# A change to a kernel

A Trainium2 kernel in Tile for eight cores. Each change is traced through the code before it is run; then its result is given, and at the end why.

## The inputs

From the reference program:

~~~python
D_MODEL = 2048
BATCH = 1
SEQ = 512
DEPTH = 1
HEAD_DIM = 128
N_HEADS = D_MODEL // HEAD_DIM
N_HEADS_A = N_HEADS // 2
N_HEADS_B = N_HEADS - N_HEADS_A
WIDTH_A = N_HEADS_A * HEAD_DIM
WIDTH_B = N_HEADS_B * HEAD_DIM
DIL_CONFIGS = ((128, 1), (512, 4), (2048, 16))
DIL_BLOCK = 128
NSA_KV_GROUPS = 2
NSA_HPG = N_HEADS_B // NSA_KV_GROUPS
KV_WIDTH_B = NSA_KV_GROUPS * HEAD_DIM
CMP_BLOCK = 32
CMP_STRIDE = 16
CMP_HIDDEN = 2 * HEAD_DIM
SEL_BLOCK = 64
SEL_TOP_N = 16
SEL_FORCED_LOCAL = 2
SEL_Q_CHUNK = 64
FORCE_BONUS = 1.0e3
WIN_SIZE = 512
WIN_BLOCK = 128
N_GATES = 3
FFN_HIDDEN = -(-(8 * D_MODEL) // (3 * 256)) * 256
RMS_EPS = 1e-6
NEG_INF = -1e30
COL_SIZES = (WIDTH_A, WIDTH_A, WIDTH_A,
             WIDTH_B,
             KV_WIDTH_B, KV_WIDTH_B,
             KV_WIDTH_B, KV_WIDTH_B,
             KV_WIDTH_B, KV_WIDTH_B,
             N_HEADS_B * N_GATES)
P_IN = sum(COL_SIZES)
kernel_name = "hybrid_dilated_nsa_swiglu_block"
def setup_float32(seed: int = 0) -> dict:
    key = jax.random.key(0)
    ks = jax.random.split(key, 20)
    f32 = jnp.float32
    nrm = lambda k, shape, fan_in: jax.random.normal(k, shape, f32) * (fan_in ** -0.5)
    gain = lambda k, shape: 1.0 + 0.02 * jax.random.normal(k, shape, f32)
    return {
        "x": jax.random.normal(ks[0], (BATCH, SEQ, D_MODEL), f32),
        "norm1_g": gain(ks[1], (DEPTH, D_MODEL)),
        "w_in": nrm(ks[2], (DEPTH, D_MODEL, P_IN), D_MODEL),
        "cmp_pe_k": 0.1 * jax.random.normal(ks[3], (DEPTH, CMP_BLOCK, HEAD_DIM), f32),
        "cmp_w1_k": nrm(ks[4], (DEPTH, CMP_BLOCK * HEAD_DIM, CMP_HIDDEN), CMP_BLOCK * HEAD_DIM),
        "cmp_w2_k": nrm(ks[5], (DEPTH, CMP_HIDDEN, HEAD_DIM), CMP_HIDDEN),
        "cmp_pe_v": 0.1 * jax.random.normal(ks[6], (DEPTH, CMP_BLOCK, HEAD_DIM), f32),
        "cmp_w1_v": nrm(ks[7], (DEPTH, CMP_BLOCK * HEAD_DIM, CMP_HIDDEN), CMP_BLOCK * HEAD_DIM),
        "cmp_w2_v": nrm(ks[8], (DEPTH, CMP_HIDDEN, HEAD_DIM), CMP_HIDDEN),
        "grp_norm_a": gain(ks[9], (DEPTH, WIDTH_A)),
        "grp_norm_b": gain(ks[10], (DEPTH, WIDTH_B)),
        "w_out": nrm(ks[11], (DEPTH, WIDTH_A + WIDTH_B, D_MODEL), WIDTH_A + WIDTH_B),
        "norm2_g": gain(ks[12], (DEPTH, D_MODEL)),
        "w_gate": nrm(ks[13], (DEPTH, D_MODEL, FFN_HIDDEN), D_MODEL),
        "w_up": nrm(ks[14], (DEPTH, D_MODEL, FFN_HIDDEN), D_MODEL),
        "w_down": nrm(ks[15], (DEPTH, FFN_HIDDEN, D_MODEL), FFN_HIDDEN),
        "final_g": gain(ks[16], (D_MODEL,)),
    }
def setup_float32(seed=0):
    import zlib
    import numpy as np
    out = dict(_drawn_inputs(seed))
    spreads = {}
    factors = {'norm1_g': 2.71,
     'cmp_pe_k': 8.0,
     'grp_norm_a': 15.389,
     'grp_norm_b': 15.802,
     'norm2_g': 5.2,
     'final_g': 8.433,
     'cmp_pe_v': 3.109}
    for name, (base, spread) in spreads.items():
        noise = np.random.default_rng([zlib.crc32(name.encode()), seed]).standard_normal(out[name].shape)
        drawn = base * np.exp(spread * noise) if base else spread * noise
        out[name] = __import__('jax').numpy.asarray(drawn.astype(out[name].dtype))
    for name, factor in factors.items():
        out[name] = (out[name] * factor).astype(out[name].dtype)
    return out
def setup_inputs():
    return {k: jnp.asarray(v).astype(jnp.bfloat16) for k, v in setup_float32(0).items()}
~~~

## The kernel

This version passes the check below. Lines that stand in the diff are not repeated here, as marked.

~~~python
import numpy as np
import concourse.bass as bass
from concourse import mybir
from concourse.libnrt import (
    PhysicalAddress,
    get_dma_mask_from_physical,
    logical_to_physical_core_id,
)
BF = mybir.dt.bfloat16
F32 = mybir.dt.float32
ACTF = mybir.ActivationFunctionType
ALU = mybir.AluOpType
AX = mybir.AxisListType
S, D, HD = 512, 2048, 128
FF = 5632
FC = FF // 8
NODE = 128
NEG = -1e30
EPS = 1e-6
SCALE = 1.0 / float(np.sqrt(128.0))
C8 = ("core_a", "core_b", "hbm")
def input_shard_spec():
    return {
        "w_gate": (None, None, C8),
        "w_up": (None, None, C8),
        "w_down": (None, C8, None),
        "w_out": (None, None, C8),
        "norm2_g": (None, C8),
        "grp_norm_a": (None, C8),
        "grp_norm_b": (None, C8),
    }
def _tables():
    i = np.arange(1, 17, dtype=np.float64)
    slopes = np.exp2(-8.0 * i / 16).astype(np.float32).astype(np.float64)
    sa, sb = slopes[0::2], slopes[1::2]
    p = np.arange(128)[:, None]
    j = np.arange(512)[None, :]
    d = p + 384 - j
    mult = ((d >= 0) & (d <= 128)).astype(int) + ((d >= 0) & (d % 4 == 0)) + ((d >= 0) & (d % 16 == 0))
    lnm = np.where(mult > 0, np.log(np.maximum(mult, 1)), 0.0)
    t = np.arange(512).reshape(4, 128).T[:, :, None]
    c = np.arange(31)[None, None, :]
    rel = t - (16 * c + 31)
    out = np.zeros((8, 128, 1024 + 124), np.float32)
    for r in range(8):
        out[r, :, 0:512] = np.where(mult > 0, -sa[r] * d + lnm, NEG)
        out[r, :, 512:1024] = np.where(d >= 0, -sb[r] * d, NEG)
        out[r, :, 1024:] = np.where(rel >= 0, -sb[r] * rel, NEG).reshape(128, 124)
    return out
def _group_plan(node_parity):
    phys_of = [logical_to_physical_core_id(lg, node_parity, trn_type="TRN2") for lg in range(NODE)]
    progs = {}
    for lg, ps in enumerate(phys_of):
        first = lg - lg % 4
        taken, writes = 0, []
        for pd in phys_of[first : first + 4]:
            free = get_dma_mask_from_physical(ps, pd) & ~taken
            mine = [e for e in range(16) if free >> e & 1][:4]
            assert len(mine) == 4
            eng = sum(1 << e for e in mine)
            taken |= eng
            writes.append((pd, eng))
        progs[ps] = (lg % 8, writes)
    return progs
def _group_send(tc, cc, sem, pieces_of_rank):
    plans = {}
    for arm in tc.SwitchCoreId([mybir.EngineType.Pool], n=4 * NODE):
        par = arm.node_id_4 & 1
        if par not in plans:
            plans[par] = _group_plan(par)
        rank, writes = plans[par][arm.pa.phys]
        trs = []
        for pd, eng in writes:
            pa = PhysicalAddress.from_phys(pd)
            pieces = [
                ([src], [bass.Dst(dst, rid=pa.rid, pnc=pa.pnc, write_sem=sem.sem)])
                for src, dst in pieces_of_rank(rank)
            ]
            trs.append(bass.RemoteDMATransfer(dma_engine_mask=eng, pieces=pieces))
        cc.remote_dma_fused(trs)
def kernel(tc, ins, outs):
    nc = tc.nc
    out = outs[0]
    pid = nc.partition_id()
    r4 = pid % 4
    G8 = [list(range(8))]
    v, s, g, te = nc.vector, nc.scalar, nc.gpsimd, nc.tensor
    tabs_d = nc.inline_tensor(_tables(), "biastabs")
    ident_d = nc.inline_tensor(np.eye(128, dtype=np.float32), "ident32")
    bo = np.kron(np.eye(16), np.ones((8, 8))).astype(np.float32)
    blk_d = nc.inline_tensor(bo, "blockones")
    with (
# ... lines 93 to 99 stand in the diff
        T = lambda name, shape, dt=BF: cst.tile(shape, dt, name=name)
        O = lambda name, shape, off, dt=BF: ovl.tile(shape, dt, name=name, offset=off)
        xt = [O(f"xt{i}", [128, D], 40960 + 4096 * i) for i in range(4)]
        ident = T("ident", [128, 128], F32)
        identb = T("identb", [128, 128])
        ones32 = T("ones32", [128, 128], F32)
        vecs = T("vecs", [128, 128])
# ... lines 107 to 113 stand in the diff
        wdn = O("wdn", [128, 6, D], 0)
        xown = T("xown", [128, 4, 256])
        gf = T("gf", [128, 256])
        blk = T("blk", [128, 128], F32)
# ... lines 118 to 168 stand in the diff
        v.memset(mhalf[:], -0.5)
        onesb = T("onesb", [128, 4])
        v.memset(onesb[:], 0.0)
        v.memset(onesb[:, 0:1], 1.0)
        v.memset(onesb[:, 3:4], 1.0)
        sel16 = T("sel16", [16, 2])
        v.tensor_copy(sel16[:, :], ident[0:16, 0:16].rearrange("p (r a) -> p a r", a=2)[:, :, 0])
        for r in range(1, 8):
            v.tensor_tensor(sel16[:], sel16[:], ident[0:16, 2 * r : 2 * r + 2], op=ALU.add)
        vps = ptp.tile([128, 1024], BF, tag="tp")
# ... lines 179 to 195 stand in the diff
            def bcast(dst, src, **kw):
                sem = take()
                dst = dst[:, :] if dst in fall else dst[:]
                n = cc.remote_dma_broadcast_einops(dst, src, remote_sem=sem, **kw)
                cc.wait_inc(sem, n, acquire=[dst])
            def rsqrt_cols(dst, src, mul, n):
                tmp = wk.tile([128, 8], F32, tag="rsq")
                v.tensor_scalar(tmp[:, 0:n], src, mul, EPS, op0=ALU.mult, op1=ALU.add)
                g.tensor_tensor(dst, tmp[:, 0:n], mhalf[:, 0:n], op=ALU.pow)
            def bcast_cols(dst, cols, n):
                ps = ptp.tile([128, 512], F32, tag="tp")
                for i in range(n):
                    dg = wk.tile([128, 128], F32, tag="dg32")
                    v.tensor_scalar(dg[:], ident[:], cols[:, i : i + 1], None, op0=ALU.mult)
                    te.matmul(ps[:, 128 * i : 128 * i + 128], ones32[:], dg[:], start=True, stop=True)
                v.tensor_copy(dst, ps[:, 0 : 128 * n])
            xT = O("xT", [128, 16, S], 24576)
            ssq = T("ssq", [128, 4], F32)
            rstd = T("rstd", [128, 4], F32)
            rbc = T("rbc", [128, S], F32)
            junk = O("junk", [128, D], 65536)
            junk2 = T("junk2", [128, 256])
            kvT = T("kvT", [128, S])
            kaT, qaT, qbT = T("kaT", [128, S]), T("qaT", [128, S]), T("qbT", [128, S])
# ... lines 220 to 226 stand in the diff
                        ps = ptp.tile([128, 8, 128], BF, tag="tp")
                        for j in range(8):
                            k = 8 * q + j
                            te.transpose(ps[:, j, :], xt[i][:, 128 * k : 128 * k + 128], identb[:])
                        v.tensor_tensor(
                            xT[:, 8 * q : 8 * q + 8, 128 * i : 128 * i + 128],
                            ps[:],
                            vc[:, 8 * q : 8 * q + 8].unsqueeze(2).to_broadcast([128, 8, 128]),
# ... lines 235 to 251 stand in the diff
                        te.matmul(ps[:, 0:195], xT[:, k, 128 * i : 128 * i + 128], wt[:, k, 0:195], start=k == 0, stop=k == 15)
                    rc = rstd[:, i : i + 1]
                    s.activation(vsw[:, i, :], ps[:, 128:192], ACTF.Copy, scale=rc)
                    s.activation(vA[:, i, :], ps[:, 0:128], ACTF.Copy, scale=rc)
                    gx = wk.tile([128, 3], F32, tag="gx")
                    v.tensor_scalar(gx[:], ps[:, 192:195], rc, 0.5, op0=ALU.mult, op1=ALU.mult)
# ... lines 258 to 325 stand in the diff
                dg = wk.tile([128, 128], BF, tag="dgb")
                if gate is None:
                    v.tensor_scalar(dg[:], identb[:], ri[:], None, op0=ALU.mult)
# ... lines 329 to 337 stand in the diff
                pt = ptp.tile([128, 512], F32, tag="tp")
# ... lines 339 to 383 stand in the diff
            def out_half(h):
                for ii in range(2):
                    i = 2 * h + ii
                    cs = slice(128 * ii, 128 * ii + 128)
                    pss = pac.tile([128, 512], F32, tag="acc")
                    te.matmul(pss[:, 0:2], ssall[h][:, cs], sel16[:], start=True, stop=True)
                    ro = wk.tile([128, 2], F32, tag="ro")
                    rsqrt_cols(ro[:], pss[:, 0:2], 1.0 / 1024, 2)
                    pab = []
                    for a in range(2):
                        ps = pmm.tile([128, 512], F32, tag="mm")
                        for r in range(8):
                            te.matmul(ps[:, 0:256], oall[h][:, r, a, cs], wo[:, 8 * a + r, :], start=r == 0, stop=r == 7)
                        pab.append(ps)
                    hh = hres[:, i, :]
                    v.scalar_tensor_tensor(hh, pab[0][:, 0:256], ro[:, 0:1], xown[:, i, :], op0=ALU.mult, op1=ALU.add)
                    v.scalar_tensor_tensor(hh, pab[1][:, 0:256], ro[:, 1:2], hh, op0=ALU.mult, op1=ALU.add)
                    s.activation(junk2[:], hh, ACTF.Square, accum_out=s2send[h][:, ii : ii + 1])
                    hb = wk.tile([128, 256], BF, tag="hb")
                    v.tensor_copy(hb[:], hh)
                    pt = ptp.tile([128, 1024], BF, tag="tp")
                    for j in range(2):
                        te.transpose(pt[:, 128 * j : 128 * j + 128], hb[:, 128 * j : 128 * j + 128], identb[:])
                        v.tensor_scalar(hsend[h][:, j, cs], pt[:, 128 * j : 128 * j + 128], vc[:, 16 + j : 17 + j], None, op0=ALU.mult)
                bcast(hall[h], hsend[h][:], repeat="R p a f -> S p R a f")
                bcast(s2all[h], s2send[h][:], repeat="R p a -> S p R a")
            actT = O("actT", [128, 6, S], 57344)
            def ffn_half(h):
                hs = slice(256 * h, 256 * h + 256)
                s2 = wk.tile([128, 2], F32, tag="s2")
                v.tensor_reduce(s2[:], s2all[h][:].rearrange("p r a -> p a r"), axis=AX.X, op=ALU.add)
                r2 = wk.tile([128, 2], F32, tag="r2")
                rsqrt_cols(r2[:], s2[:], 1.0 / D, 2)
                rb = O(f"rb{h}", [128, 256], 69632 + 1024 * h, F32)
                bcast_cols(rb[:], r2, 2)
                def proj(c0):
                    ps = pmm.tile([128, 512], F32, tag="mm")
# ... lines 421 to 444 stand in the diff
                    ps = pmm.tile([128, 512], F32, tag="mm")
                    for k in range(6):
                        kk = 128 if k < 5 else 64
                        te.matmul(
                            ps[:], actT[0:kk, k, 128 * i : 128 * i + 128], wdn[0:kk, k, 512 * c : 512 * c + 512],
                            start=k == 0, stop=k == 5,
                        )
                    if c % 2:
                        s.copy(pb[:, 512 * c : 512 * c + 512], ps[:])
                    else:
                        v.tensor_copy(pb[:, 512 * c : 512 * c + 512], ps[:])
# ... lines 456 to 462 stand in the diff
                s.activation(junk2[:], ps[:, 0:256], ACTF.Square, accum_out=sq[:])
                p1 = pac.tile([128, 512], F32, tag="acc")
# ... lines 465 to 482 stand in the diff
~~~

## The check

Each version is built for the chip and then run in the instruction-level simulator with its race detector on. The run must end, and the outputs must be finite and agree with the reference within bounds. A version can fail by a data race, a semaphore race, a deadlock, NaN or inf, wrong values, a read of memory that it has not written, or a refusal by the build. The simulator fills memory that was never written with NaN and refuses most reads of bytes that still belong to an earlier tile. Tile gives a tile its slot at its first write; tiles of one tag take their slots in the order in which the code first writes them, while other ready work may be reordered; a deadlock over slots is found when the kernel is built. The race detector takes semaphore waits and drains, with what follows from them, as order. Queue order serves between TensorE's matmuls and transposes, except in the row-tile case below; on another engine it does not order a compute instruction's write after an earlier compute instruction's read, whatever the distance. It also counts as data races, when nothing orders them, two engines on one PSUM bank and 32-partition quadrant, reads included; two matmuls from different row tiles of one tiling mode into one bank and quadrant; and two Pool instructions in which different Q7 cores both read or both write the same 16 partitions, the cores being counted from each operand's start partition. A wait on an engine's compute instruction covers its earlier compute instructions. Most reads of SBUF or PSUM bytes last written under another tensor's name are refused, padding included.

## Change 1, to the kernel above

~~~diff
--- before.py
+++ after.py
@@ -93,7 +93,8 @@
         tc.sbuf_pool(name="cst", bufs=1) as cst,
         tc.sbuf_pool(name="ovl", bufs=1) as ovl,
         tc.sbuf_pool(name="wk", bufs=3) as wk,
-        tc.psum_pool(name="pmm", bufs=4) as pmm,
+        tc.psum_pool(name="pmm", bufs=2) as pmm,
+        tc.psum_pool(name="psc", bufs=2) as psc,
         tc.psum_pool(name="ptp", bufs=2) as ptp,
         tc.psum_pool(name="pac", bufs=2) as pac,
     ):
@@ -107,7 +108,7 @@
         wd = O("wd", [128, 16, 512], 0)
         wt = O("wt", [128, 16, 196], 16384)
         tabs = T("tabs", [128, 1148], F32)
-        w1k, w1v = O("w1k", [128, 32, 64], 57344), O("w1v", [128, 32, 64], 61440)
+        w1k, w1v = O("w1k", [128, 8, 256], 57344), O("w1v", [128, 8, 256], 61440)
         w2k, w2v = T("w2k", [128, 2, 128]), T("w2v", [128, 2, 128])
         wo = T("wo", [128, 16, 256])
         wgu = [O("wgu0", [128, 4, 2 * FC], 40960)] + [T(f"wgu{i}", [128, 4, 2 * FC]) for i in range(1, 4)]
@@ -118,51 +119,63 @@
         x2 = ins["x"][0]
         w_in = ins["w_in"][0].rearrange("(k p) c -> p k c", p=128)
         sy = nc.sync
+        flow = []
+        def ld(dst, src, depth=3):
+            inst = sy.dma_start(out=dst, in_=src)
+            if len(flow) >= depth:
+                tc.add_manual_dep(
+                    inst.ins,
+                    flow[-depth].ins.name,
+                    mybir.DependencyInfo(mybir.DependencyClass.Sync, mybir.DependencyReason.DATA),
+                    reason="bounded prefetch queue",
+                )
+            flow.append(inst)
         def wcol(dst, off, n):
-            sy.dma_start(out=dst, in_=w_in[:, :, bass.ds(off, n)])
-        sy.dma_start(out=xt[0][:], in_=x2[0:128, :])
+            ld(dst, w_in[:, :, bass.ds(off, n)])
+        ld(xt[0][:], x2[0:128, :])
         s.dma_start(out=ident[:], in_=ident_d[:, :])
-        sy.dma_start(out=xt[1][:], in_=x2[128:256, :])
         g.memset(vecs[:], 0.0)
         s.dma_start(out=vecs[0:16, :], in_=ins["norm1_g"][0].rearrange("(k p) -> k p", p=128))
-        s.dma_start(out=vecs[16:18, :], in_=ins["norm2_g"][0].rearrange("(k p) -> k p", p=128))
-        s.dma_start(out=vecs[18:19, :], in_=ins["grp_norm_a"][0:1, :])
-        s.dma_start(out=vecs[19:20, :], in_=ins["grp_norm_b"][0:1, :])
-        s.dma_start(out=vecs[32:64, :], in_=ins["cmp_pe_k"][0])
-        s.dma_start(out=vecs[64:96, :], in_=ins["cmp_pe_v"][0])
-        for t, off in enumerate((4096, 4352, 4608, 5120)):
-            wcol(wd[:, :, 32 * t : 32 * t + 32], pid * 32 + off, 32)
-        sy.dma_start(out=xt[2][:], in_=x2[256:384, :])
-        sy.dma_start(out=xt[3][:], in_=x2[384:512, :])
-        wcol(wt[:, :, 128:160], pid * 32 + 4864, 32)
-        wcol(wt[:, :, 160:192], pid * 32 + 5376, 32)
+        ld(xt[1][:], x2[128:256, :])
+        g.dma_start(out=vecs[16:18, :], in_=ins["norm2_g"][0].rearrange("(k p) -> k p", p=128))
+        g.dma_start(out=vecs[18:19, :], in_=ins["grp_norm_a"][0:1, :])
+        g.dma_start(out=vecs[19:20, :], in_=ins["grp_norm_b"][0:1, :])
+        g.dma_start(out=vecs[32:64, :], in_=ins["cmp_pe_k"][0])
+        g.dma_start(out=vecs[64:96, :], in_=ins["cmp_pe_v"][0])
+        hi3 = (r4 + 1) // 4
+        g128 = (pid // 4) * 128
+        wcol(wd[:, :, 0:128], r4 * 256 + hi3 * 256 + g128 + 4096, 128)
+        ld(xt[2][:], x2[256:384, :])
+        ld(xt[3][:], x2[384:512, :])
+        r2 = r4 // 2
+        wcol(wt[:, :, 128:192], r2 * 384 + r4 * 64 + g128 + 4864, 64)
         wcol(wt[:, :, 192:195], pid * 3 + 5632, 3)
         wcol(wt[:, :, 0:128], pid * 128 + 2048, 128)
         wcol(wd[:, :, 128:256], pid * 128 + 1024, 128)
         wcol(wd[:, :, 256:384], pid * 128, 128)
+        ld(tabs[:], tabs_d[bass.ds(pid, 1), :, :].squeeze(0))
         wcol(wd[:, :, 384:512], pid * 128 + 3072, 128)
-        sy.dma_start(out=tabs[:], in_=tabs_d[bass.ds(pid, 1), :, :].squeeze(0))
         for w1, nm in ((w1k, "cmp_w1_k"), (w1v, "cmp_w1_v")):
-            sy.dma_start(out=w1[:], in_=ins[nm][0].rearrange("(l p) c -> p l c", p=128)[:, :, bass.ds(r4 * 64, 64)])
+            ld(w1[:], ins[nm][0].rearrange("(l p) c -> p l c", p=128)[:, bass.ds(r4 * 8, 8), :])
         for w2, nm in ((w2k, "cmp_w2_k"), (w2v, "cmp_w2_v")):
-            sy.dma_start(out=w2[:], in_=ins[nm][0].rearrange("(j p) c -> p j c", p=128))
-        for i in range(4):
-            sy.dma_start(out=xown[:, i, :], in_=x2[128 * i : 128 * i + 128, bass.ds(pid * 256, 256)])
-        sy.dma_start(out=wo[:], in_=ins["w_out"][0].rearrange("(k p) c -> p k c", p=128))
+            ld(w2[:], ins[nm][0].rearrange("(j p) c -> p j c", p=128))
+        wov = ins["w_out"][0].rearrange("(k p) c -> p k c", p=128)
+        for k in (0, 8):
+            ld(wo[:, k : k + 8, :], wov[:, k : k + 8, :], 2)
+        ld(xown[:], x2.rearrange("(i p) c -> p i c", p=128)[:, :, bass.ds(pid * 256, 256)], 2)
         wgv = ins["w_gate"][0].rearrange("(k p) c -> p k c", p=128)
         wuv = ins["w_up"][0].rearrange("(k p) c -> p k c", p=128)
         for k in range(0, 16, 4):
-            sy.dma_start(out=wgu[k // 4][:, :, 0:704], in_=wgv[:, k : k + 4, :])
-            sy.dma_start(out=wgu[k // 4][:, :, 704:768], in_=wuv[:, k : k + 4, 640:704])
-            sy.dma_start(out=wgu[k // 4][:, :, 768:1408], in_=wuv[:, k : k + 4, 0:640])
-        sy.dma_start(out=blk[:], in_=blk_d[:, :])
+            ld(wgu[k // 4][:, :, 0:704], wgv[:, k : k + 4, :], 2)
+            ld(wgu[k // 4][:, :, 704:768], wuv[:, k : k + 4, 640:704], 2)
+            ld(wgu[k // 4][:, :, 768:1408], wuv[:, k : k + 4, 0:640], 2)
+        ld(blk[:], blk_d[:, :], 2)
         gfv = ins["final_g"].rearrange("(f n) -> f n", f=8)
-        for t in range(16):
-            g.dma_start(out=gf[8 * t : 8 * t + 8, :], in_=gfv)
+        ld(gf[:].rearrange("(t f) n -> t f n", f=8), gfv.unsqueeze(0).to_broadcast([16, 8, 256]), 2)
         wdv = ins["w_down"][0]
         for j in range(5):
-            sy.dma_start(out=wdn[:, j, :], in_=wdv[128 * j : 128 * j + 128, :])
-        sy.dma_start(out=wdn[0:64, 5, :], in_=wdv[640:704, :])
+            ld(wdn[:, j, :], wdv[128 * j : 128 * j + 128, :], 2)
+        ld(wdn[0:64, 5, :], wdv[640:704, :], 2)
         v.tensor_copy(identb[:], ident[:])
         v.memset(ones32[:], 1.0)
         mhalf = T("mhalf", [128, 8], F32)
@@ -179,17 +192,18 @@
         te.transpose(vps[:, 0:128], vecs[:], identb[:])
         vc = T("vc", [128, 128], F32)
         v.tensor_copy(vc[:], vps[:, 0:128])
-        kT = [T(f"kT{t}", [128, S]) for t in range(4)]
+        kT = [T(f"kT{t}", [128, 528]) for t in range(4)]
         vS, vW = T("vS", [128, 4, 128]), T("vW", [128, 4, 128])
-        hkr, hvr = T("hkr", [128, 2, 32]), T("hvr", [128, 2, 32])
+        NB = (15, 16)
+        hpr = [T(f"hpr{h}", [128, 4, 4 * NB[h]], F32) for h in range(2)]
         oall = [T(f"oall{h}", [128, 8, 2, 256]) for h in range(2)]
         ssall = [T(f"ssall{h}", [16, 256]) for h in range(2)]
         hall = [T(f"hall{h}", [128, 8, 2, 256]) for h in range(2)]
         s2all = [T(f"s2all{h}", [128, 8, 2], F32) for h in range(2)]
         prec = [T(f"prec{t}", [128, 8, 256]) for t in range(4)]
         fall = [nc.dram_tensor(f"fall{t}", [1024, 256], BF) for t in range(4)]
-        shared = kT + [vS, vW, hkr, hvr] + oall + ssall + hall + s2all + prec + fall
-        with tc.collective(replica_groups=G8, shared_outs=[b[:, :] if b in fall else b[:] for b in shared], sems=19) as cc:
+        shared = kT + [vS, vW] + hpr + oall + ssall + hall + s2all + prec + fall
+        with tc.collective(replica_groups=G8, shared_outs=[b[:, :] if b in fall else b[:] for b in shared], sems=20) as cc:
             sems = list(cc.sems)
             def take():
                 return sems.pop(0)
@@ -220,7 +234,7 @@
             vA = T("vA", [128, 4, 128])
             vsw = T("vsw", [128, 4, 64])
             gates = T("gates", [128, 4, 3], F32)
-            def in_half(h):
+            def in_norm(h):
                 for i in (2 * h, 2 * h + 1):
                     s.activation(junk[:], xt[i][:], ACTF.Square, accum_out=ssq[:, i : i + 1])
                     for q in range(2):
@@ -235,17 +249,17 @@
                             op=ALU.mult,
                         )
                 rsqrt_cols(rstd[:, 2 * h : 2 * h + 2], ssq[:, 2 * h : 2 * h + 2], 1.0 / D, 2)
+                bcast_cols(rbc[:, 256 * h : 256 * h + 256], rstd[:, 2 * h : 2 * h + 2], 2)
+            def dmaj(h, j, dst, scl):
                 hs = slice(256 * h, 256 * h + 256)
-                bcast_cols(rbc[:, hs], rstd[:, 2 * h : 2 * h + 2], 2)
-                def dmaj(j, dst, scl):
-                    ps = pmm.tile([128, 512], F32, tag="mm")
-                    for k in range(16):
-                        te.matmul(ps[:, 0:256], wd[:, k, 128 * j : 128 * j + 128], xT[:, k, hs], start=k == 0, stop=k == 15)
-                    if scl is None:
-                        v.tensor_tensor(dst[:, hs], ps[:, 0:256], rbc[:, hs], op=ALU.mult)
-                    else:
-                        v.scalar_tensor_tensor(dst[:, hs], ps[:, 0:256], scl, rbc[:, hs], op0=ALU.mult, op1=ALU.mult)
-                dmaj(0, kvT, None)
+                ps = pmm.tile([128, 512], F32, tag="mm")
+                for k in range(16):
+                    te.matmul(ps[:, 0:256], wd[:, k, 128 * j : 128 * j + 128], xT[:, k, hs], start=k == 0, stop=k == 15)
+                if scl is None:
+                    v.tensor_tensor(dst[:, hs], ps[:, 0:256], rbc[:, hs], op=ALU.mult)
+                else:
+                    v.scalar_tensor_tensor(dst[:, hs], ps[:, 0:256], scl, rbc[:, hs], op0=ALU.mult, op1=ALU.mult)
+            def tok(h):
                 for i in (2 * h, 2 * h + 1):
                     ps = pmm.tile([128, 512], F32, tag="mm")
                     for k in range(16):
@@ -258,68 +272,70 @@
                     gt = wk.tile([128, 3], F32, tag="gt")
                     s.activation(gt[:], gx[:], ACTF.Tanh)
                     v.tensor_scalar(gates[:, i, :], gt[:], 0.5, 0.5, op0=ALU.mult, op1=ALU.add)
+            def send_kv(h):
+                hs = slice(256 * h, 256 * h + 256)
                 sem = take()
                 def pieces(rank):
                     r = rank % 4
-                    pc = [(kvT[32 * t : 32 * t + 32, hs], kT[t][32 * r : 32 * r + 32, hs]) for t in range(4)]
+                    pc = [(kvT[:, hs], kT[r][:, hs])]
+                    dst = (vS, vW)[r // 2]
+                    c = 64 * (r % 2)
                     for i in (2 * h, 2 * h + 1):
-                        for t, dst in enumerate((vS, vW)):
-                            pc.append((vsw[:, i, 32 * t : 32 * t + 32], dst[:, i, 32 * r : 32 * r + 32]))
+                        pc.append((vsw[:, i, :], dst[:, i, c : c + 64]))
                     return pc
                 _group_send(tc, cc, sem, pieces)
-                cc.wait_inc(sem, 16, acquire=[t[:, hs] for t in kT] + [t[:, 2 * h : 2 * h + 2, :] for t in (vS, vW)])
-                dmaj(1, kaT, None)
-                dmaj(2, qaT, SCALE)
-                dmaj(3, qbT, SCALE)
-            in_half(0)
-            in_half(1)
+                cc.wait_inc(
+                    sem, 16, acquire=[t[:, hs] for t in kT] + [t[:, 2 * h : 2 * h + 2, :] for t in (vS, vW)], expected_ns=2500
+                )
             kcmp = T("kcmp", [128, 31])
-            vcmp = T("vcmp", [31, 128])
-            hk, hv = T("hk", [64, 32]), T("hv", [64, 32])
-            v.memset(hk[:], 0.0)
-            v.memset(hv[:], 0.0)
-            for t, (w1, hh) in enumerate(((w1k, hk), (w1v, hv))):
-                kp = O(f"kp{t}", [128, 32, 31], 69632 + 2048 * t)
-                c0 = 32 + 32 * t
-                for l0 in (0, 16):
-                    src = kT[t][:, l0 : l0 + 496].rearrange("p (c l) -> p l c", l=16)
-                    v.tensor_tensor(
-                        kp[:, l0 : l0 + 16, :], src,
-                        vc[:, c0 + l0 : c0 + l0 + 16].unsqueeze(2).to_broadcast([128, 16, 31]), op=ALU.add,
-                    )
+            vcmp = [T("vcmp0", [15, 128]), T("vcmp1", [31, 128])]
+            hh = T("hh", [128, 2, 2, 31])
+            def compress(h):
+                nb, c0 = NB[h], 15 * h
+                kp = O(f"kp{h}", [128, 2, 8, 16], 69632 + 512 * h)
                 ps = pac.tile([128, 512], F32, tag="acc")
-                for l in range(32):
-                    te.matmul(ps[0:64, 0:31], w1[:, l, :], kp[:, l, :], start=l == 0, stop=l == 31)
-                th = wk.tile([64, 31], F32, tag="th")
-                s.activation(th[:], ps[0:64, 0:31], ACTF.Tanh, scale=0.5)
-                v.tensor_scalar(th[:], th[:], 0.5, 0.5, op0=ALU.mult, op1=ALU.add)
-                v.tensor_tensor(hh[:, 0:31], ps[0:64, 0:31], th[:], op=ALU.mult)
-            sem = take()
-            def hpieces(rank):
-                r = rank % 4
-                o = 64 * (r % 2)
-                return [(hk[:], hkr[o : o + 64, r // 2, :]), (hv[:], hvr[o : o + 64, r // 2, :])]
-            _group_send(tc, cc, sem, hpieces)
-            cc.wait_inc(sem, 16, acquire=[hkr[:], hvr[:]])
-            ps = pac.tile([128, 512], F32, tag="acc")
-            for j in range(2):
-                te.matmul(ps[:, 0:31], w2k[:, j, :], hkr[:, j, 0:31], start=j == 0, stop=j == 1)
-            s.copy(kcmp[:], ps[:, 0:31])
-            ps = pac.tile([128, 512], F32, tag="acc")
-            for j in range(2):
-                te.matmul(ps[0:31, 0:128], hvr[:, j, 0:31], w2v[:, j, :], start=j == 0, stop=j == 1)
-            s.copy(vcmp[:], ps[0:31, 0:128])
-            def soft(sps, n, tab, gate, clampmax):
+                for t, w1 in enumerate((w1k, w1v)):
+                    src = kT[t][:, bass.ds(r4 * 8 + 16 * c0, 16 * nb)].rearrange("p (c l) -> p l c", l=16)[:, 0:8, :]
+                    pe = vc[:, bass.ds(r4 * 8 + 32 + 32 * t, 8)].unsqueeze(2).to_broadcast([128, 8, nb])
+                    v.tensor_tensor(kp[:, t, :, 0:nb], src, pe, op=ALU.add)
+                    for j in range(2):
+                        o = (2 * t + j) * nb
+                        for l in range(8):
+                            te.matmul(
+                                ps[:, o : o + nb], w1[:, l, 128 * j : 128 * j + 128], kp[:, t, l, 0:nb], start=l == 0, stop=l == 7
+                            )
+                hs = O(f"hs{h}", [128, 4 * nb], 70656 + 256 * h, F32)
+                v.tensor_copy(hs[:], ps[:, 0 : 4 * nb])
+                sem = take()
+                _group_send(tc, cc, sem, lambda rank: [(hs[:], hpr[h][:, rank % 4, :])])
+                cc.wait_inc(sem, 16, acquire=[hpr[h][:]], expected_ns=2500)
+                hx = wk.tile([128, 64], F32, tag="hx")
+                v.tensor_reduce(hx[:, 0 : 4 * nb], hpr[h][:].rearrange("p r f -> p f r"), axis=AX.X, op=ALU.add)
+                th = wk.tile([128, 64], F32, tag="th")
+                s.activation(th[:, 0 : 4 * nb], hx[:, 0 : 4 * nb], ACTF.Tanh, scale=0.5)
+                v.tensor_scalar(th[:, 0 : 4 * nb], th[:, 0 : 4 * nb], 0.5, 0.5, op0=ALU.mult, op1=ALU.add)
+                v.tensor_tensor(
+                    hh[:, :, :, c0 : c0 + nb],
+                    hx[:, 0 : 4 * nb].rearrange("p (t j c) -> p t j c", t=2, j=2),
+                    th[:, 0 : 4 * nb].rearrange("p (t j c) -> p t j c", t=2, j=2),
+                    op=ALU.mult,
+                )
+                ps = pac.tile([128, 512], F32, tag="acc")
+                for j in range(2):
+                    te.matmul(ps[:, 0:nb], w2k[:, j, :], hh[:, 0, j, c0 : c0 + nb], start=j == 0, stop=j == 1)
+                n = c0 + nb
+                for j in range(2):
+                    te.matmul(ps[0:n, 128:256], hh[:, 1, j, 0:n], w2v[:, j, :], start=j == 0, stop=j == 1)
+                s.copy(kcmp[:, c0 : c0 + nb], ps[:, 0:nb])
+                s.copy(vcmp[h][:], ps[0:n, 128:256])
+            def soft(sps, n, tab, gate, floor):
                 sb = wk.tile([128, 512], F32, tag="sb")
-                v.tensor_tensor(sb[:, 0:n], sps, tab, op=ALU.add)
                 nm = wk.tile([128, 1], F32, tag="nm")
-                v.tensor_reduce(nm[:], sb[:, 0:n], axis=AX.X, op=ALU.max, negate=True)
-                if clampmax:
-                    v.tensor_scalar(nm[:], nm[:], 1e20, None, op0=ALU.min)
+                v.tensor_tensor_reduce(sb[:, 0:n], sps, tab, -1.0, 1e20 if floor else 3e38, ALU.add, ALU.min, nm[:])
                 pb = wk.tile([128, 512], BF, tag="pb")
                 rs = wk.tile([128, 1], F32, tag="rs")
-                s.activation(pb[:, 0:n], sb[:, 0:n], ACTF.Exp, bias=nm[:], accum_out=rs[:])
-                if clampmax:
+                s.activation(pb[:, 0:n], sb[:, 0:n], ACTF.Exp, bias=nm[:], scale=-1.0, accum_out=rs[:])
+                if floor:
                     v.tensor_scalar(rs[:], rs[:], 1e-30, None, op0=ALU.max)
                 ri = wk.tile([128, 1], F32, tag="ri")
                 v.reciprocal(ri[:], rs[:])
@@ -329,9 +345,9 @@
                 else:
                     v.tensor_scalar(dg[:], identb[:], ri[:], gate, op0=ALU.mult, op1=ALU.mult)
                 return pb, dg
-            def attn(i, qT, kTt, tab0, gate, vf, ops, first, last, ev):
+            def attn(i, qT, kTt, tab0, gate, vf, ops, first, last):
                 n = 128 * (i + 1)
-                sps = pmm.tile([128, 512], F32, tag="mm")
+                sps = psc.tile([128, 512], F32, tag="sc")
                 te.matmul(sps[:, 0:n], qT[:, 128 * i : 128 * i + 128], kTt[:, 0:n], start=True, stop=True)
                 t0 = tab0 + 384 - 128 * i
                 pb, dg = soft(sps[:, 0:n], n, tabs[:, t0 : t0 + n], gate, False)
@@ -339,45 +355,47 @@
                 for kb in range(i + 1):
                     te.matmul(pt[:, 128 * kb : 128 * kb + 128], pb[:, 128 * kb : 128 * kb + 128], dg[:], start=True, stop=True)
                 ptb = wk.tile([128, 512], BF, tag="ptb")
-                if ev:
-                    s.copy(ptb[:, 0:n], pt[:, 0:n])
-                else:
-                    v.tensor_copy(ptb[:, 0:n], pt[:, 0:n])
+                s.copy(ptb[:, 0:n], pt[:, 0:n])
                 for kb in range(i + 1):
                     te.matmul(ops, vf(kb), ptb[:, 128 * kb : 128 * kb + 128], start=first and kb == 0, stop=last and kb == i)
             def attn_cmp(i, ops):
-                sps = pmm.tile([128, 512], F32, tag="mm")
-                te.matmul(sps[:, 0:31], qbT[:, 128 * i : 128 * i + 128], kcmp[:], start=True, stop=True)
-                pb, dg = soft(sps[:, 0:31], 31, tabs[:, 1024 + 31 * i : 1055 + 31 * i], gates[:, i, 0:1], True)
+                nb = 15 if i < 2 else 31
+                sps = psc.tile([128, 512], F32, tag="sc")
+                te.matmul(sps[:, 0:nb], qbT[:, 128 * i : 128 * i + 128], kcmp[:, 0:nb], start=True, stop=True)
+                pb, dg = soft(sps[:, 0:nb], nb, tabs[:, 1024 + 31 * i : 1024 + 31 * i + nb], gates[:, i, 0:1], True)
                 pt = ptp.tile([128, 512], F32, tag="tp")
-                te.matmul(pt[0:31, 0:128], pb[:, 0:31], dg[:], start=True, stop=True)
+                te.matmul(pt[0:nb, 0:128], pb[:, 0:nb], dg[:], start=True, stop=True)
                 ptb = wk.tile([128, 512], BF, tag="ptb")
-                v.tensor_copy(ptb[0:31, 0:128], pt[0:31, 0:128])
-                te.matmul(ops, vcmp[:], ptb[0:31, 0:128], start=False, stop=True)
+                v.tensor_copy(ptb[0:nb, 0:128], pt[0:nb, 0:128])
+                te.matmul(ops, vcmp[i // 2][:], ptb[0:nb, 0:128], start=False, stop=True)
             hres = O("hres", [128, 4, 256], 65536, F32)
             osend = [O(f"osend{h}", [128, 2, 256], 52224 + 1024 * h) for h in range(2)]
             sssend = [T(f"sssend{h}", [2, 256]) for h in range(2)]
             hsend = [O(f"hsend{h}", [128, 2, 256], 54272 + 1024 * h) for h in range(2)]
             s2send = [T(f"s2send{h}", [128, 2], F32) for h in range(2)]
-            def attn_half(h):
-                osq = [wk.tile([128, 256], BF, tag="osq", name=f"osq{h}{a}") for a in range(2)]
+            osq = [[O(f"osq{h}{a}", [128, 256], 56320 + 512 * a) for a in range(2)] for h in range(2)]
+            def evac_o(h, ii, a, o):
+                cs = slice(128 * ii, 128 * ii + 128)
+                s.activation(osq[h][a][:, cs], o, ACTF.Square)
+                v.tensor_scalar(osend[h][:, a, cs], o, vc[:, 18 + a : 19 + a], None, op0=ALU.mult)
+            def attn_a(h):
+                for ii in range(2):
+                    ops = pac.tile([128, 512], F32, tag="acc")
+                    attn(2 * h + ii, qaT, kaT, 0, None, lambda kb: vA[:, kb, :], ops[:, 0:128], True, True)
+                    evac_o(h, ii, 0, ops[:, 0:128])
+            def attn_b(h):
                 for ii in range(2):
                     i = 2 * h + ii
-                    cs = slice(128 * ii, 128 * ii + 128)
-                    for a in range(2):
-                        ops = pac.tile([128, 512], F32, tag="acc")
-                        o = ops[:, 0:128]
-                        if a == 0:
-                            attn(i, qaT, kaT, 0, None, lambda kb: vA[:, kb, :], o, True, True, 1)
-                        else:
-                            attn(i, qbT, kT[2], 512, gates[:, i, 1:2], lambda kb: vS[:, kb, :], o, True, False, 0)
-                            attn(i, qbT, kT[3], 512, gates[:, i, 2:3], lambda kb: vW[:, kb, :], o, False, False, 1)
-                            attn_cmp(i, o)
-                        s.activation(osq[a][:, cs], o, ACTF.Square)
-                        v.tensor_scalar(osend[h][:, a, cs], o, vc[:, 18 + a : 19 + a], None, op0=ALU.mult)
+                    ops = pac.tile([128, 512], F32, tag="acc")
+                    o = ops[:, 0:128]
+                    attn(i, qbT, kT[2], 512, gates[:, i, 1:2], lambda kb: vS[:, kb, :], o, True, False)
+                    attn(i, qbT, kT[3], 512, gates[:, i, 2:3], lambda kb: vW[:, kb, :], o, False, False)
+                    attn_cmp(i, o)
+                    evac_o(h, ii, 1, o)
+            def send_o(h):
                 ps = pac.tile([128, 512], F32, tag="acc")
                 for a in range(2):
-                    te.matmul(ps[0:2, 0:256], onesb[:, 2 * a : 2 * a + 2], osq[a][:], start=a == 0, stop=a == 1)
+                    te.matmul(ps[0:2, 0:256], onesb[:, 2 * a : 2 * a + 2], osq[h][a][:], start=a == 0, stop=a == 1)
                 s.copy(sssend[h][:], ps[0:2, 0:256])
                 bcast(oall[h], osend[h][:], repeat="R p a f -> S p R a f")
                 bcast(ssall[h], sssend[h][:], repeat="R a f -> S (R a) f")
@@ -421,24 +439,24 @@
                     for k in range(16):
                         te.matmul(ps[:, 0:256], wgu[k // 4][:, k % 4, c0 : c0 + 128], hall[h][:, k // 2, k % 2, :], start=k == 0, stop=k == 15)
                     return ps
+                def gate_of(pg, n):
+                    gg = wk.tile([128, 256], F32, tag="sb", name="gg")
+                    v.tensor_tensor(gg[0:n, :], pg[0:n, 0:256], rb[0:n, :], op=ALU.mult)
+                    sg = wk.tile([128, 256], F32, tag="pb", name="sg")
+                    s.activation(sg[0:n, :], gg[0:n, :], ACTF.Tanh, scale=0.5)
+                    v.scalar_tensor_tensor(gg[0:n, :], sg[0:n, :], 1.0, gg[0:n, :], op0=ALU.add, op1=ALU.mult)
+                    return gg
+                def act_of(gg, pu, j, n):
+                    uu = wk.tile([128, 256], F32, tag="ptb", name="uu")
+                    v.scalar_tensor_tensor(uu[0:n, :], pu, 0.5, rb[0:n, :], op0=ALU.mult, op1=ALU.mult)
+                    v.tensor_tensor(actT[0:n, j, hs], gg[0:n, :], uu[0:n, :], op=ALU.mult)
                 for j in range(5):
-                    pg = proj(128 * j)
-                    gg = wk.tile([128, 256], F32, tag="sb")
-                    v.tensor_tensor(gg[:], pg[:, 0:256], rb[:], op=ALU.mult)
-                    sg = wk.tile([128, 256], F32, tag="pb")
-                    s.activation(sg[:], gg[:], ACTF.Silu)
+                    gg = gate_of(proj(128 * j), 128)
                     pu = proj(768 + 128 * j)
-                    uu = wk.tile([128, 256], F32, tag="ptb")
-                    v.tensor_tensor(uu[:], pu[:, 0:256], rb[:], op=ALU.mult)
-                    v.tensor_tensor(actT[:, j, hs], sg[:], uu[:], op=ALU.mult)
+                    act_of(gg, pu[:, 0:256], j, 128)
                 pg = proj(640)
-                gg = wk.tile([128, 256], F32, tag="sb")
-                v.tensor_tensor(gg[0:64, :], pg[0:64, 0:256], rb[0:64, :], op=ALU.mult)
-                sg = wk.tile([128, 256], F32, tag="pb")
-                s.activation(sg[0:64, :], gg[0:64, :], ACTF.Silu)
-                uu = wk.tile([128, 256], F32, tag="ptb")
-                v.tensor_tensor(uu[0:64, :], pg[64:128, 0:256], rb[0:64, :], op=ALU.mult)
-                v.tensor_tensor(actT[0:64, 5, hs], sg[0:64, :], uu[0:64, :], op=ALU.mult)
+                gg = gate_of(pg, 64)
+                act_of(gg, pg[64:128, 0:256], 5, 64)
             def down_tile(i):
                 pb = O(f"pbuf{i}", [128, D], 24576 + 4096 * i)
                 for c in range(4):
@@ -456,7 +474,8 @@
                 own = pb[:, bass.ds(pid * 256, 256)]
                 v.tensor_tensor(own, own, hres[:, i, :], op=ALU.add)
                 bcast(prec[i], pb[:], rearrange="R (S p) (f n) -> S (p f) R n", sizes={"S": 8, "p": 16, "f": 8})
-                ps = pmm.tile([128, 512], F32, tag="mm")
+            def fin_tile(i):
+                ps = psc.tile([128, 512], F32, tag="sc")
                 for r in range(8):
                     te.matmul(ps[:, 0:256], identb[:], prec[i][:, r, :], start=r == 0, stop=r == 7)
                 sq = wk.tile([128, 1], F32, tag="sq")
@@ -465,18 +484,37 @@
                 te.matmul(p1[:, 0:1], blk[:], sq[:], start=True, stop=True)
                 rf = wk.tile([128, 1], F32, tag="rf")
                 rsqrt_cols(rf[:], p1[:, 0:1], 1.0 / D, 1)
-                fs = O(f"fs{i}", [128, 256], 71680 + 512 * i)
+                fs = O(f"fs{i}", [128, 256], 52224 + 512 * i)
                 v.scalar_tensor_tensor(fs[:], ps[:, 0:256], rf[:], gf[:], op0=ALU.mult, op1=ALU.mult)
                 bcast(fall[i], fs[:], repeat="R p n -> S (R p) n")
                 sy.dma_start(
                     out=out[0, 128 * i : 128 * i + 128, :].flatten().rearrange("(a n) -> a n", n=16384),
                     in_=fall[i][:, :].flatten().rearrange("(a n) -> a n", n=16384),
                 )
-            attn_half(0)
-            attn_half(1)
+            def in_first(h):
+                tok(h)
+                send_kv(h)
+                dmaj(h, 1, kaT, None)
+                dmaj(h, 2, qaT, SCALE)
+                attn_a(h)
+                compress(h)
+                dmaj(h, 3, qbT, SCALE)
+                attn_b(h)
+                send_o(h)
+            for h in range(2):
+                in_norm(h)
+                dmaj(h, 0, kvT, None)
+            in_first(0)
+            in_first(1)
             out_half(0)
             out_half(1)
             ffn_half(0)
             ffn_half(1)
-            for i in range(4):
-                down_tile(i)
+            down_tile(0)
+            down_tile(1)
+            fin_tile(0)
+            down_tile(2)
+            fin_tile(1)
+            down_tile(3)
+            fin_tile(2)
+            fin_tile(3)
~~~

### Trace

1. Hunks in order.
- Pools: `pmm` goes from 4 to 2 buffers and `psc` (2) is new. `w1k`/`w1v` are reshaped to [128, 8, 256].
- Loads: `ld` adds a manual Sync edge to an earlier load. Column offsets are computed from `r4`, `vecs` rows move to the Pool queue, and `gf` becomes one DMA.
- Shared buffers: `kT` widens to 528, `hpr` replaces `hkr`/`hvr`, and there are 20 sems.
- `in_half` is split into `in_norm`, `dmaj`, `tok` and `send_kv`. `compress(h)` replaces the one-shot compression.
- `soft` uses `tensor_tensor_reduce`. Attention is split, and `osq` moves to overlay.
- The FFN gate goes through Tanh. `fin_tile` is split out, `fs` moves to offset 52224, and the call order is new.

2. PSUM: 2+2+2+2 is 8 banks, all of them. In `out_half`, `pab` holds two "mm" tiles and needs no third. In FFN, `pg` and `pu` make two. `attn_b` holds one "acc" tile while `soft` uses "sc" and the transposes use "tp"; nothing inside asks for another "acc". `fin_tile` holds one "sc" and one "acc". No slot cycle appears.

3. Column offsets. `r4 * 256 + hi3 * 256 + g128 + 4096` gives 4096, 4352, 4608 for r4=0..2; r4=3 has hi3=1, so 768+256+4096 = 5120. These are the old four offsets, and g128 chooses the KV group. `r2 * 384 + r4 * 64 + 4864` gives 4864, 4928, 5376, 5440: two halves of V-sel, two of V-win. `send_kv` sends to `kT[r]`, and to `(vS, vW)[r // 2]` at column 64*(r % 2). This agrees.

4. Does the bounded queue hang? Each edge goes from a later load to one 2 or 3 earlier on the same queue, so it points backwards. `wgu0` (40960 to 52224) waits for xt[0..2], which are released by `in_norm`; that needs only `xt`, `ident` and `vecs`, all loaded earlier or on other queues. `wdn` (0 to 24576) waits for the last reads of `wd`, `wt`: `dmaj(1, 3, …)` and `tok(1)`. Those need `tabs`, `w1`, `w2` through slots at most, all ahead of `wdn`. No edge returns.

5. `gf`: destination `gf[:].rearrange("(t f) n -> t f n", f=8)`, source `gfv.unsqueeze(0).to_broadcast([16, 8, 256])`. The Trainium skill's DMA page warns that an SBUF-side pattern whose later dim steps whole partitions mis-addresses, its example being a permuted `(k p) f -> p k f`. Here dim 0 steps 8 rows with count 16 and dim 1 steps one row with count 8. The order is preserved, so the two collapse exactly into one dim of step one row, count 128. The source repeats, which the same page allows. Whether the builder collapses the pair is not printed; this remains the open risk. If collapsed, partition 8t+f gets row f, as the 16 former DMAs gave.

6. `compress` indices. For h=0, nb=15, c0=0: `bass.ds(r4 * 8, 240)` reaches 264 for r4=3, but `[:, 0:8, :]` limits reads to 24+14*16+7 = 255, inside half 0, which `wait_inc` has acquired. For h=1, nb=16, c0=15: the slice ends at 24+240+256 = 520, within 528; the last read is 264+240+7 = 511. Columns 512 to 527 are never written and never read. The position embedding ends at column 32+32+24+8 = 96. The `w1` rows `ds(r4 * 8, 8)` match the same l range.

7. Compression sums. Four groups at columns (2t+j)*nb go one after another in one bank; each completes before the next start clears its bits, so no partial sum is lost. `hs` is [128, 4*nb] F32, and `hpr[h][:, rank % 4, :]` gets four partials, reduced over r. In `hh`, h=0 writes columns 0:15 and h=1 15:31; `hh[:, 1, j, 0:n]` with n=31 reads both, written. `vcmp[1]` has 31 rows. For i<2 all tokens are below 256, so blocks past 14 are masked anyway; nb=15 loses nothing.

8. Semaphores: 2 for kv, 2 for compress, 4 in `send_o`, 4 in `out_half`, 4 for `prec`, 4 for `fall` is 20, equal to `sems=20`. Each is taken once. `_group_send` still gives four senders four engines each, hence 16. Half 1 of a peer's send lands at columns 256:512, which half 0 readers do not touch.

9. Overlay: `kp` 69632 to 70656, `hs` 70656 to 71168, later `rb` 69632 to 71680. `osq` 56320 to 57344 lies above `hsend` (ends 56320) and over xt[3], which `in_norm(1)` finishes before attention. Both halves share `osq` offsets: could `osq10` land on live `osq00`? Its first write waits for the matmul of `send_o(0)`, whose "acc" slot is granted earlier in code order, so no cycle forms. `fs` at 52224 reuses `osend`, a broadcast source. Could the DMA still be reading? The send is an accessor of `osend`, so the release waits for it; moreover the value path through `oall`, `hall` and `prec` follows those sends.

10. `soft`: out = (sps+tab)*-1, min-reduced from 3e38 or 1e20, gives nm = -max, capped. Exp with scale -1 and bias nm gives exp(x-max). For a fully masked row sb=1e30 and nm=1e20, so exp is 0, `rs` is floored at 1e-30, and the result is 0, finite. One operand is PSUM, one SBUF: legal for VectorE.

11. FFN: gg(1+tanh(gg/2)) times 0.5·pu·rb is silu(g)·u. Tile shapes under "sb", "pb", "ptb" stay within 2048, 1024, 1024 bytes. The 64-row tail reads `pg[64:128, …]`, written by `proj(640)`.

12. Space: cst grows about 2.2 KiB; wk falls slightly and the overlay ends 2 KiB lower. Growth is about nil.

13. Weighing: indices, counts, slots and overlay reuse close. The riskiest new access is the `gf` destination, closed by its `"(t f) n -> t f n"` order, which merges into one partition step. The forecast is a pass, with mis-addressed `gf` as the main alternative.

Verdict before the run: it passes the check (chance of passing: 72 in 100).

### Result

The version read memory that it had not written, or went out of bounds.

~~~text
concourse.bass_interp.WorkerFailure: Worker process crashed during simulation: 1 (exit code 1), 2 (exit code 1), 3 (exit code 1), 4 (exit code 1), 5 (exit code 1), 7 (exit code 1), 8 (exit code 1)
Worker 1 raised ValueError: gf_144: access pattern [[2048, 16], [1, 2048]] at element offset 0, with 2-byte elements, spans bytes [0, 4096) of each partition, counted from the tensor's first byte there, but the tensor's bytes there are [0, 512). On trn2 a run past the end does not wrap into the next partition: it lands on whatever is allocated after the tensor in the same one. Keep the access inside the tensor, or allocate one tensor that covers the whole range
(The other workers' errors are in this exception's `raised`, and on stderr.)
~~~

## Trying a fix

Step 5 of the trace saw the risk, but its hoped-for partition merge does not happen. In `gf_144`, 2048 is 8 rows of 256 elements, count 16; `f` and `n` instead merge into [1, 2048], 4096 bytes against a 512-byte row. Separate eight-row destinations keep dim 0 on rows.

~~~diff
--- before.py
+++ after.py
@@ -172,5 +172,6 @@
         ld(blk[:], blk_d[:, :], 2)
         gfv = ins["final_g"].rearrange("(f n) -> f n", f=8)
-        ld(gf[:].rearrange("(t f) n -> t f n", f=8), gfv.unsqueeze(0).to_broadcast([16, 8, 256]), 2)
+        for t in range(16):
+            ld(gf[8 * t : 8 * t + 8, :], gfv, 2)
         wdv = ins["w_down"][0]
         for j in range(5):
~~~

Each load now has dim 0 stepping one row, count 8, and 256 elements inside it; sixteen slices fill all 128 partitions. The queue bound stays, and its edges still point backwards. No space is added. The main risk is a second fault hidden behind the early stop, such as the dynamic `kT` slices or the overlay tiles, none of which has yet been shown to run through. A pass is more likely than not. Chance of passing: 72 in 100.

The patched version passed the check.

The run confirms that row-wise destinations close the fault and that no other fault in the version fails this check; the patched version was not run on a chip. The patch cures the fault. It gives up the single `gf` DMA: sixteen loads, each with a manual edge to the load two before it, now stand in the bounded queue ahead of the `wdn` loads. No other printed load splits the partitions of its SBUF side this way.

## Why change 1 failed

The deciding rule is the Trainium skill's DMA page: the partition comes from dim 0 only, and later steps run on inside the same partition. The removed loop kept each destination at eight rows through dim 0. A chip would be harmed: by the same page the DMA runs and overwrites whatever follows `gf` in sixteen partitions, while the other 112 rows of `gf` stay unloaded (not run).

The trace in hindsight. Step 5 found the place and named the rule, then rested on a merge of `t` with `f` that it had not seen the builder make. The pair that merged was `f` with `n`.

Even without any merge, `f` is a later dim that steps a whole row. The page's rule covers that whether or not the order is permuted; the quoted `(k p) f -> p k f` is its example, not its limit.

Step 13 repeats the error by naming the `"(t f) n -> t f n"` order as what closes the access. The deciding counts of steps 2, 6 and 8 hold, and the patched version passed without a change to them.

To carry over. When several DMAs into partition slices are folded into one, write out the SBUF side's [step, count] pairs. A later dim that steps a whole row with a count above one, or a last dim longer than the row, as in the merged [1, 2048] here, runs out of the tensor within the partition, even if the partitions are meant to be visited in order. The page exempts only a destination walked through a DGE shape register.
